# A change to a kernel

A Trainium2 kernel in Tile for eight cores. Each change is traced through the code before it is run; then its result is given, and at the end why.

## The inputs

From the reference program:

~~~python
D_MODEL = 2048
BATCH = 1
SEQ = 256
DEPTH = 1
ATTN_WIDTH = D_MODEL // 2
ATTN_HEAD_DIM = 128
N_ATTN_HEADS = ATTN_WIDTH // ATTN_HEAD_DIM
SSM_WIDTH = D_MODEL - ATTN_WIDTH
SSM_HEAD_DIM = 64
N_SSM_HEADS = SSM_WIDTH // SSM_HEAD_DIM
N_SSM_GROUPS = 2
SSM_HEADS_PER_GROUP = N_SSM_HEADS // N_SSM_GROUPS
D_STATE = 128
SSM_CONV = 4
SSM_CHUNK = 256
SSM_CONV_CH = SSM_WIDTH + 2 * N_SSM_GROUPS * D_STATE
MOBA_BLOCK = 256
MOBA_TOPK = 3
MOBA_Q_CHUNK = 32
REL_BUCKETS = 32
REL_MAX_DIST = 128
FFN_DIM = 5632
FFN_CONV = 3
IN_COLS = 3 * ATTN_WIDTH + 2 * SSM_WIDTH + 2 * N_SSM_GROUPS * D_STATE + N_SSM_HEADS
EPS = 1e-6
kernel_name = 'hymba_moba_ssd_convffn_adaln'
_drawn_inputs = setup_float32
def setup_float32(seed: int = 0) -> dict:
    key = jax.random.key(0)
    ks = jax.random.split(key, 24)
    f32 = jnp.float32
    nrm = lambda k, shape, sc: jax.random.normal(k, shape, f32) * sc
    dt0 = jnp.exp(jax.random.uniform(ks[10], (DEPTH, N_SSM_HEADS), f32)
                  * (math.log(0.1) - math.log(0.001)) + math.log(0.001))
    return {
        'x': nrm(ks[0], (BATCH, SEQ, D_MODEL), 1.0),
        'c': nrm(ks[1], (BATCH, D_MODEL), 1.0),
        'w_ada': nrm(ks[2], (DEPTH, D_MODEL, 6 * D_MODEL), 0.5 * D_MODEL ** -0.5),
        'b_ada': nrm(ks[3], (DEPTH, 6 * D_MODEL), 0.01),
        'norm_mix_g': 1.0 + nrm(ks[4], (DEPTH, D_MODEL), 0.05),
        'w_in': nrm(ks[5], (DEPTH, D_MODEL, IN_COLS), D_MODEL ** -0.5),
        'rel_bias': nrm(ks[6], (REL_BUCKETS, N_ATTN_HEADS), 0.2),
        'attn_norm_g': 1.0 + nrm(ks[7], (DEPTH, ATTN_WIDTH), 0.05),
        'conv_ssm_w': nrm(ks[8], (DEPTH, SSM_CONV, SSM_CONV_CH), SSM_CONV ** -0.5),
        'conv_ssm_b': nrm(ks[9], (DEPTH, SSM_CONV_CH), 0.01),
        'dt_bias': dt0 + jnp.log(-jnp.expm1(-dt0)),
        'a_log': jnp.log(jax.random.uniform(ks[11], (DEPTH, N_SSM_HEADS), f32, 1.0, 16.0)),
        'd_skip': 1.0 + nrm(ks[12], (DEPTH, N_SSM_HEADS), 0.1),
        'ssm_norm_g': 1.0 + nrm(ks[13], (DEPTH, SSM_WIDTH), 0.05),
        'w_out': nrm(ks[14], (DEPTH, ATTN_WIDTH + SSM_WIDTH, D_MODEL), (ATTN_WIDTH + SSM_WIDTH) ** -0.5),
        'norm_ffn_g': 1.0 + nrm(ks[15], (DEPTH, D_MODEL), 0.05),
        'w_up': nrm(ks[16], (DEPTH, D_MODEL, 2 * FFN_DIM), D_MODEL ** -0.5),
        'conv_ffn_w': nrm(ks[17], (DEPTH, FFN_CONV, 2 * FFN_DIM), FFN_CONV ** -0.5),
        'conv_ffn_b': nrm(ks[18], (DEPTH, 2 * FFN_DIM), 0.01),
        'w_down': nrm(ks[19], (DEPTH, FFN_DIM, D_MODEL), FFN_DIM ** -0.5),
        'final_norm_g': 1.0 + nrm(ks[20], (D_MODEL,), 0.05),
    }
def setup_float32(seed=0):
    import zlib
    import numpy as np
    out = dict(_drawn_inputs(seed))
    spreads = {}
    factors = {'b_ada': 3.818,
     'norm_mix_g': 3.261,
     'rel_bias': 2.914,
     'attn_norm_g': 5.412,
     'conv_ssm_b': 21.467,
     'd_skip': 111.785,
     'ssm_norm_g': 4.974,
     'norm_ffn_g': 3.674,
     'conv_ffn_b': 8.0}
    for name, (base, spread) in spreads.items():
        noise = np.random.default_rng([zlib.crc32(name.encode()), seed]).standard_normal(out[name].shape)
        drawn = base * np.exp(spread * noise) if base else spread * noise
        out[name] = __import__('jax').numpy.asarray(drawn.astype(out[name].dtype))
    for name, factor in factors.items():
        out[name] = (out[name] * factor).astype(out[name].dtype)
    return out
def setup_inputs():
    return {k: jnp.asarray(v).astype(jnp.bfloat16) for k, v in setup_float32(0).items()}
~~~

## The kernel

This version passes the check below.

~~~python
import math
import ml_dtypes
import numpy as np
import concourse.bass as bass
from concourse import mybir
BF = mybir.dt.bfloat16
F32 = mybir.dt.float32
AF = mybir.ActivationFunctionType
OP = mybir.AluOpType
AX = mybir.AxisListType
ET = mybir.EngineType
NEG = -1.0e30
EPS = 1e-6
D = 2048
S = 256
KT = 16
FF = 5632
FS = 704
GROUPS = [list(range(8))]
def input_shard_spec():
    c8 = ("core_a", "core_b", "hbm")
    c4 = ("core_b", "hbm")
    return {
        "norm_mix_g": (None, c8),
        "rel_bias": (None, c4),
        "attn_norm_g": (None, c4),
        "ssm_norm_g": (None, c4),
        "dt_bias": (None, c4),
        "a_log": (None, c4),
        "d_skip": (None, c4),
        "w_out": (None, None, c8),
        "norm_ffn_g": (None, c8),
        "w_down": (None, None, c8),
        "final_norm_g": (c8,),
    }
def _const_tables():
    i = np.arange(128)
    ident = np.eye(128, dtype=np.float32)
    flip = np.ascontiguousarray(ident[::-1])
    ones = np.ones((128, 128), np.float32)
    upper = (i[:, None] <= i[None, :]).astype(np.float32)
    big = np.concatenate([ident, flip, upper, ones, upper], axis=1)
    hot = np.zeros((33, 384), np.float32)
    m = np.arange(383)
    dist = 255 - m
    n = np.maximum(dist, 0)
    nf = np.maximum(n, 16).astype(np.float32)
    large = 16 + (np.log(nf / np.float32(16)) / np.float32(math.log(128 / 16)) * np.float32(16)).astype(np.int32)
    large = np.minimum(large, 31)
    bucket = np.where(n < 16, n, large)
    for j in range(383):
        if dist[j] >= 0:
            hot[bucket[j], j] = 1.0
        else:
            hot[32, j] = NEG
    selm = np.zeros((8, 4 * 128), np.float32)
    selm[0:4, 0:128] = 1.0 / 1024
    selm[4:6, 128:256] = 1.0 / 512
    selm[6:8, 256:384] = 1.0 / 512
    selm[:, 384:512] = 1.0 / 2048
    b = ml_dtypes.bfloat16
    return big.astype(b), hot.astype(b), selm.astype(b)
def kernel(tc, ins, outs):
    nc = tc.nc
    big_np, hot_np, sel_np = _const_tables()
    big_d = nc.inline_tensor(big_np, name="k_big")
    hot_d = nc.inline_tensor(hot_np, name="k_hot")
    sel_d = nc.inline_tensor(sel_np, name="k_sel")
    u_d = nc.dram_tensor("u_scratch", [2, 384], BF)
    x, c = ins["x"], ins["c"]
    w_ada, w_in, w_up = ins["w_ada"], ins["w_in"], ins["w_up"]
    w_out, w_down = ins["w_out"], ins["w_down"]
    pid = nc.partition_id()
    sync_dep = mybir.DependencyInfo(mybir.DependencyClass.Sync, mybir.DependencyReason.DATA)
    with (
        tc.sbuf_pool(name="sb", bufs=1) as sb,
        tc.psum_pool(name="ps", bufs=6) as psp,
        tc.psum_pool(name="acc", bufs=1) as accp,
    ):
        cnt = [0]
        def T(shape, dt=BF, name=None, tag=None, **kw):
            cnt[0] += 1
            nm = name or f"t{cnt[0]}"
            return sb.tile(shape, dt, name=nm, tag=tag or nm, **kw)
        def PS(dt=F32, name=None):
            cnt[0] += 1
            return psp.tile([128, 512 if dt == F32 else 1024], dt, name=name or f"p{cnt[0]}", tag="bank")
        dn = [accp.tile([128, 512], F32, name=f"dn{i}") for i in range(2)]
        def busy(n):
            for _ in range(n):
                nc.tensor.matmul(dn[1][:, 0:512], ident, big[:, 0:512], start=True, stop=True)
        def spin(n):
            for _ in range(n):
                nc.tensor.matmul(dn[1][:, 0:1], ident, big[:, 0:1], start=True, stop=True)
        weights = []
        def wload(out, in_, eng=None, depth=4):
            i = (eng or nc.sync).dma_start(out=out, in_=in_)
            if depth and len(weights) >= depth:
                tc.add_manual_dep(i.ins, weights[-depth].ins.name, sync_dep, reason="pace")
            weights.append(i)
            return i
        c_sb = T([16, 128], name="c_sb")
        nc.scalar.dma_start(out=c_sb[:], in_=c[0, :].rearrange("(k p) -> k p", p=128))
        big = T([128, 640], name="big")
        nc.scalar.dma_start(out=big[:], in_=big_d[:, :])
        ident = big[:, 0:128]
        flip = big[:, 128:256]
        upper = big[:, 256:384]
        ones = big[:, 384:512]
        tri_full = big[:, 256:512]
        gmask = big[:, 256:640]
        ada_src = w_ada[0].rearrange("(k p) (n c) -> p k n c", p=128, c=D)
        ada = {}
        def load_ada(kind, depth, parts=range(4), after=None):
            if kind not in ada:
                ada[kind] = T([128, KT, 256], name=f"ada{kind}", tag="ada" if kind != 5 else "H", bufs=3 if kind != 5 else 2)
            t = ada[kind]
            for h in parts:
                i = wload(t[:, 4 * h : 4 * h + 4, :], ada_src[:, 4 * h : 4 * h + 4, kind, bass.ds(pid * 256, 256)], depth=depth)
                if after is not None and h == parts[0]:
                    tc.add_manual_dep(i.ins, after.ins.name, sync_dep, reason="leave the DMA queues to the exchange")
        x_sb = T([128, 2, D], name="x_sb", tag="x0")
        for i in range(2):
            nc.sync.dma_start(out=x_sb[:, i, :], in_=x[0, 128 * i : 128 * i + 128, :])
        load_ada(1, 0)
        rows1 = T([16, 128], name="rows1")
        nc.sync.dma_start(
            out=rows1[0:12, :],
            in_=ins["b_ada"][0].rearrange("(n c) -> n c", c=D)[:, bass.ds(pid * 256, 256)].rearrange("n (i p) -> n i p", p=128),
        )
        nc.sync.dma_start(out=rows1[12:14, :], in_=ins["norm_mix_g"][0].rearrange("(i p) -> i p", p=128))
        nc.sync.dma_start(out=rows1[14:16, :], in_=ins["norm_ffn_g"][0].rearrange("(i p) -> i p", p=128))
        load_ada(0, 0)
        a = pid // 4
        arm_index = {e: 1 - a for e in (ET.PE, ET.Activation, ET.DVE)}
        j4 = pid % 4
        g2 = j4 // 2
        w_in_t = w_in[0].rearrange("(k p) c -> p k c", p=128)
        win = T([128, KT, 768], name="win", tag="A")
        wdt = T([128, KT, 4], name="wdt")
        off = [
            pid * 256 + a * 2048,
            pid * 256 + a * 2048 + 1024,
            nc.s_assert_within((1 - a) * (j4 * 256) + a * (g2 * 128 + 3072) + 2048, 2048, 5248, skip_runtime_bounds_check_because="pid is in range(8)"),
            nc.s_assert_within((1 - a) * (j4 * 256) + a * (g2 * 128 + 3200) + 2176, 2176, 5504, skip_runtime_bounds_check_because="pid is in range(8)"),
        ]
        wid = [256, 256, 128, 128]
        pos = [0, 256, 512, 640]
        def load_win(s_, after=None, parts=range(4)):
            kk = KT // 4
            for h in parts:
                i = wload(
                    win[:, kk * h : kk * h + kk, pos[s_] : pos[s_] + wid[s_]],
                    w_in_t[:, kk * h : kk * h + kk, bass.ds(off[s_], wid[s_])],
                )
                if after is not None and h == parts[0]:
                    tc.add_manual_dep(i.ins, after.ins.name, sync_dep, reason="leave the DMA queues to the exchange")
        load_win(0, parts=range(2))
        hot = T([33, 384], name="hot")
        rel = T([33, 2], name="rel")
        nc.gpsimd.memset(rel[:], 1.0)
        nc.gpsimd.dma_start(out=hot[:], in_=hot_d[:, :])
        nc.gpsimd.dma_start(out=rel[0:32, :], in_=ins["rel_bias"][:, :])
        rows2 = T([24, 128], name="rows2")
        cw = ins["conv_ssm_w"][0]
        cb = ins["conv_ssm_b"]
        nc.gpsimd.dma_start(out=rows2[0:8, :], in_=cw[:, bass.ds(j4 * 256, 256)].rearrange("t (i p) -> t i p", p=128))
        nc.gpsimd.dma_start(out=rows2[8:12, :], in_=cw[:, bass.ds(g2 * 128 + 1024, 128)])
        nc.gpsimd.dma_start(out=rows2[12:16, :], in_=cw[:, bass.ds(g2 * 128 + 1280, 128)])
        nc.gpsimd.dma_start(out=rows2[16:18, :], in_=cb[0:1, bass.ds(j4 * 256, 256)].rearrange("o (i p) -> (o i) p", p=128))
        nc.gpsimd.dma_start(out=rows2[18:19, :], in_=cb[0:1, bass.ds(g2 * 128 + 1024, 128)])
        nc.gpsimd.dma_start(out=rows2[19:20, :], in_=cb[0:1, bass.ds(g2 * 128 + 1280, 128)])
        nc.gpsimd.dma_start(out=rows2[20:22, :], in_=ins["attn_norm_g"][0].rearrange("(i p) -> i p", p=128))
        nc.gpsimd.dma_start(out=rows2[22:24, :], in_=ins["ssm_norm_g"][0].rearrange("(i p) -> i p", p=128))
        hv = T([128, 3, 4], name="hv")
        for i, nm in enumerate(("dt_bias", "a_log", "d_skip")):
            nc.gpsimd.dma_start(out=hv[:, i, :], in_=bass.AP(ins[nm], 0, [[0, 128], [1, 4]]))
        xo = T([128, 2, 256], name="xo")
        nc.gpsimd.dma_start(out=xo[:], in_=x[0].rearrange("(i p) d -> p i d", p=128)[:, :, bass.ds(pid * 256, 256)])
        nc.gpsimd.dma_start(out=wdt[:], in_=w_in_t[:, :, bass.ds(j4 * 4 + 5632, 4)])
        def columns(rows, n, name, dt=F32):
            p = PS(BF)
            nc.tensor.transpose(p[:, 0:n], rows[0:n, :], ident[0:n, 0:n])
            t = T([128, n], dt, name=name)
            nc.vector.tensor_copy(t[:], p[:, 0:n])
            return t
        def mod_dots(kind):
            p = PS()
            for i in range(2):
                for k in range(KT):
                    nc.tensor.matmul(p[:, i : i + 1], ada[kind][:, k, 128 * i : 128 * i + 128], sc[:, k : k + 1], start=(k == 0), stop=(k == KT - 1))
            return p
        def mod_vec(kind):
            p = mod_dots(kind)
            t = T([128, 2], F32, name=f"mod{kind}")
            nc.vector.tensor_tensor(t[:], p[:, 0:2], v1[:, 2 * kind : 2 * kind + 2], op=OP.add)
            return t
        def gather(dst, src, pattern):
            with tc.collective(replica_groups=GROUPS, shared_outs=[dst], sems=1) as cc:
                (recv,) = cc.sems
                inc = cc.remote_dma_broadcast_einops(dst, src, remote_sem=recv, repeat=pattern)
                cc.wait_inc(recv, inc, acquire=[dst])
        mark_t = T([128, 1], F32, name="mark_t")
        def gathers(*triples, marked=None, waits=()):
            mark = None
            with tc.collective(replica_groups=GROUPS, shared_outs=[t[0] for t in triples], sems=len(triples)) as cc:
                incs = []
                waited = 0
                for n, (d, s_, p_) in enumerate(triples):
                    incs.append(cc.remote_dma_broadcast_einops(d, s_, remote_sem=cc.sems[n], repeat=p_, sizes={"q": 4} if "q" in p_ else None))
                    if n == marked:
                        mark = tc.keep_in_program_order(nc.gpsimd.memset(mark_t[:], 0.0))
                    ready = len(triples) if n == len(triples) - 1 else waits[n] if waits else 0
                    for m in range(waited, ready):
                        cc.wait_inc(cc.sems[m], incs[m], acquire=[triples[m][0]])
                    waited = max(waited, ready)
            return mark
        sc = T([128, 16], name="sc")
        ce = T([128, 16], F32, name="ce")
        gs = T([128, 2, 2], F32, name="gs")
        gsa = T([128, 8, 2, 2], F32, name="gsa")
        junk = T([128, D], name="junk", tag="wo")
        ss = T([128, 2], F32, name="ss")
        rs = T([128, 2], F32, name="rs")
        eps_t = T([128, 1], F32, name="eps_t")
        xT = T([128, KT, S], name="xT", tag="H", bufs=2)
        hT = T([128, KT, S], name="hT", tag="H", bufs=2)
        scr = T([128, 8 * 2 * 258], name="scr", tag="E2")
        dg = scr[:, 0:2048].rearrange("p (i c) -> p i c", i=16)
        u_sb = T([2, 384], name="u_sb")
        bias_r = T([128, 2, 256], name="bias_r")
        xoT = T([128, 2, S], name="xoT")
        pad = T([128, 4, 4 + S], name="pad")
        identf = T([128, 128], F32, name="identf")
        with tc.manual_schedule(engines={ET.PE, ET.Activation, ET.DVE, ET.Pool}):
            nc.vector.memset(eps_t[:], EPS)
            nc.gpsimd.memset(pad[:], 0.0)
            nc.gpsimd.tensor_copy(identf[:], ident)
            nc.scalar.preload_act_table_set("natural_log_exp_and_others")
            pc = PS(BF)
            nc.tensor.transpose(pc[:, 0:16], c_sb[:], ident[0:16, 0:16])
            nc.scalar.activation(ce[:], pc[:, 0:16], AF.Exp, scale=-1.0)
            nc.vector.tensor_scalar(ce[:], ce[:], 1.0, None, op0=OP.add)
            nc.vector.reciprocal(ce[:], ce[:])
            nc.vector.tensor_tensor(sc[:], ce[:], pc[:, 0:16], op=OP.mult)
            spin(48)
            busy(12)
            for i in range(2):
                nc.scalar.activation(junk[:], x_sb[:, i, :], AF.Square, accum_out=ss[:, i : i + 1])
                nc.scalar.activation(rs[:, i : i + 1], ss[:, i : i + 1], AF.Ln, bias=eps_t[:], scale=1.0 / D)
                nc.scalar.activation(rs[:, i : i + 1], rs[:, i : i + 1], AF.Exp, scale=-0.5)
                nc.vector.tensor_scalar(x_sb[:, i, :], x_sb[:, i, :], rs[:, i : i + 1], None, op0=OP.mult)
            v1 = columns(rows1, 16, "v1")
            m1 = mod_vec(1)
            nc.vector.scalar_tensor_tensor(gs[:, 0, :], m1[:], 1.0, v1[:, 12:14], op0=OP.add, op1=OP.mult)
            def turn_x(q):
                p = PS(BF)
                for kk in range(4):
                    for i in range(2):
                        k = 4 * q + kk
                        nc.tensor.transpose(p[:, 256 * kk + 128 * i : 256 * kk + 128 * i + 128], x_sb[:, i, 128 * k : 128 * k + 128], ident)
                dst = xT[:, 4 * q : 4 * q + 4, :].rearrange("p k t -> p (k t)")
                if q % 2:
                    nc.vector.tensor_copy(dst, p[:])
                else:
                    nc.scalar.copy(dst, p[:])
            def shift_dots(k0, k1):
                for k in range(k0, k1):
                    for i in range(2):
                        nc.tensor.matmul(p0[i][:, 0:1], ada[0][:, k, 128 * i : 128 * i + 128], sc[:, k : k + 1], start=(k == 0), stop=(k == KT - 1))
            turn_x(0)
            turn_x(1)
            p0 = [PS() for i in range(2)]
            turn_x(2)
            shift_dots(0, 8)
            turn_x(3)
            shift_dots(8, KT)
            for i in range(2):
                gs_done = nc.vector.tensor_tensor(gs[:, 1, i : i + 1], p0[i][:, 0:1], v1[:, i : i + 1], op=OP.add)
            load_win(0, gs_done, parts=(2, 3))
            load_win(2)
            load_win(3)
            load_win(1)
            v2 = columns(rows2, 24, "v2")
            pu = PS()
            nc.tensor.matmul(pu[0:2, 0:384], rel[:], hot[:], start=True, stop=True)
            nc.vector.tensor_copy(u_sb[:], pu[0:2, 0:384])
            gather(gsa[:], gs[:], "R p a b -> S p R a b")
            nc.gpsimd.dma_start(out=u_d[:, :], in_=u_sb[:])
            busy(4)
            for k in range(KT):
                s1 = gsa[:, k // 2, 0, k % 2 : k % 2 + 1]
                s2 = gsa[:, k // 2, 1, k % 2 : k % 2 + 1]
                if k % 3 == 2:
                    nc.scalar.activation(hT[:, k, :], xT[:, k, :], AF.Identity, bias=s2, scale=s1)
                else:
                    nc.vector.tensor_scalar(hT[:, k, :], xT[:, k, :], s1, s2, op0=OP.mult, op1=OP.add)
            for i in range(8):
                nc.gpsimd.tensor_scalar(dg[:, i, :], ident, v2[:, i : i + 1], None, op0=OP.mult)
            nc.gpsimd.dma_start(out=bias_r[:], in_=bass.AP(u_d, 0, [[1, 128], [384, 2], [1, 256]]))
            for i in range(8, 16):
                nc.gpsimd.tensor_scalar(dg[:, i, :], ident, v2[:, i : i + 1], None, op0=OP.mult)
            sel = T([8, 512], name="sel")
            nc.gpsimd.dma_start(out=sel[:], in_=sel_d[:, :])
            rows3 = T([44, 128], name="rows3")
            fw = ins["conv_ffn_w"][0].rearrange("t (g c) -> t g c", c=FF)
            fb = ins["conv_ffn_b"].rearrange("t (g c) -> t g c", c=FF)
            for g in range(2):
                nc.gpsimd.dma_start(out=rows3[15 * g : 15 * g + 15, :], in_=fw[:, g, bass.ds(pid * FS, 640)].rearrange("t (i p) -> t i p", p=128))
                nc.gpsimd.dma_start(out=rows3[33 + 5 * g : 38 + 5 * g, :], in_=fb[0, g : g + 1, bass.ds(pid * FS, 640)].rearrange("o (i p) -> (o i) p", p=128))
            nc.gpsimd.dma_start(out=rows3[30:33, :].rearrange("t (g c) -> t g c", g=2), in_=fw[:, :, bass.ds(pid * FS + 640, 64)])
            nc.gpsimd.dma_start(out=rows3[43:44, :].rearrange("t (g c) -> t g c", g=2), in_=fb[:, :, bass.ds(pid * FS + 640, 64)])
            fin_g = T([128, 256], name="fin_g")
            nc.gpsimd.dma_start(out=fin_g[:], in_=bass.AP(ins["final_norm_g"], 0, [[0, 128], [1, 256]]))
        load_ada(2, 4)
        load_ada(4, 4)
        load_ada(3, 4)
        wo = T([128, KT, 256], name="wo", tag="wo")
        def load_out(h, after=None):
            i = wload(wo[:, 4 * h : 4 * h + 4, :], w_out[0].rearrange("(k p) c -> p k c", p=128)[:, 4 * h : 4 * h + 4, :])
            if after is not None:
                tc.add_manual_dep(i.ins, after.ins.name, sync_dep, reason="leave the DMA queues to the exchange")
        load_out(0)
        load_out(1)
        load_out(2)
        load_out(3)
        wu = T([128, KT, 2, FS], name="wu")
        wu_src = w_up[0].rearrange("(k p) (g c) -> p k g c", p=128, c=FF)
        def load_up(c0, c1, after=None, first=0, parts=range(8)):
            for g in range(2):
                for kq in range(4):
                    if 4 * g + kq not in parts:
                        continue
                    i = wload(wu[:, 4 * kq : 4 * kq + 4, g, c0:c1], wu_src[:, 4 * kq : 4 * kq + 4, g, bass.ds(pid * FS + c0, c1 - c0)])
                    if after is not None and 4 * g + kq == first:
                        tc.add_manual_dep(i.ins, after.ins.name, sync_dep, reason="leave the DMA queues to the exchange")
        pay1 = [T([128, S], name=f"pay1_{h}") for h in range(2)]
        st1 = T([1, 2, S], name="st1")
        def proj(p, c0, w=128, o0=0):
            for k in range(KT):
                nc.tensor.matmul(p[:, o0 : o0 + S], win[:, k, c0 : c0 + w], hT[:, k, :], start=(k == 0), stop=(k == KT - 1))
        def hilo(dst, p):
            nc.scalar.copy(dst[:, 0, :], p)
            return nc.vector.tensor_tensor(dst[:, 1, :], p, dst[:, 0, :], op=OP.subtract)
        mods = {k: T([128, 2], F32, name=f"mod{k}") for k in (2, 3, 4, 5)}
        def mod_add(kind, p):
            nc.vector.tensor_tensor(mods[kind][:], p[:, 0:2], v1[:, 2 * kind : 2 * kind + 2], op=OP.add)
        def turn_xo():
            pxo = PS(BF)
            for dt_ in range(2):
                for i in range(2):
                    nc.tensor.transpose(pxo[:, 256 * dt_ + 128 * i : 256 * dt_ + 128 * i + 128], xo[:, i, 128 * dt_ : 128 * dt_ + 128], ident)
            return pxo
        def copy_xo(pxo):
            nc.vector.tensor_copy(xoT[:].rearrange("p a t -> p (a t)"), pxo[:, 0:512])
        def attn_arm():
            qk = T([128, 4, S], name="qk")
            v_sb = T([128, 2, 256], name="v_sb")
            sq = T([128, 2, S], name="sqa")
            mx = T([128, 4], F32, name="mx")
            sm = T([128, 4], F32, name="sm")
            prs = [T([128, 384], name=f"pr{h}") for h in range(2)]
            pTs = [T([128, 384], name=f"pT{h}") for h in range(2)]
            spans = ((0, 256), (256, 384))
            def qk_proj(m):
                p = PS()
                proj(p, 128 * m)
                if m < 2:
                    nc.scalar.activation(qk[:, m, :], p[:, 0:S], AF.Identity, scale=128.0**-0.5)
                else:
                    nc.vector.tensor_copy(qk[:, m, :], p[:, 0:S])
            def logits(h):
                ps_ = PS()
                nc.tensor.matmul(ps_[:, 0:256], flip, bias_r[:, h, :], start=True, stop=False)
                nc.tensor.matmul(ps_[:, 0:256], qk[:, h, 128:256], qk[:, 2 + h, :], start=False, stop=True)
                nc.tensor.matmul(ps_[:, 256:384], flip, bias_r[:, h, 128:256], start=True, stop=False)
                nc.tensor.matmul(ps_[:, 256:384], qk[:, h, 0:128], qk[:, 2 + h, 0:128], start=False, stop=True)
                for i, (lo, hi) in enumerate(spans):
                    n = 2 * h + i
                    nc.vector.tensor_reduce(mx[:, n : n + 1], ps_[:, lo:hi], axis=AX.X, op=OP.max, negate=True)
                    nc.scalar.activation(prs[h][:, lo:hi], ps_[:, lo:hi], AF.Exp, bias=mx[:, n : n + 1], accum_out=sm[:, n : n + 1])
            def norm(h):
                nc.vector.reciprocal(sm[:, 2 * h : 2 * h + 2], sm[:, 2 * h : 2 * h + 2])
                for i, (lo, hi) in enumerate(spans):
                    nc.vector.tensor_scalar(prs[h][:, lo:hi], prs[h][:, lo:hi], sm[:, 2 * h + i : 2 * h + i + 1], None, op0=OP.mult)
            def vproj(i):
                p = PS()
                for k in range(KT):
                    nc.tensor.matmul(p[:, 0:256], hT[:, k, 128 * i : 128 * i + 128], win[:, k, 512:768], start=(k == 0), stop=(k == KT - 1))
                nc.scalar.copy(v_sb[:, i, :], p[:, 0:256])
            def turn(h):
                pt = PS(BF)
                nc.tensor.transpose(pt[:, 0:128], prs[h][:, 256:384], ident)
                nc.tensor.transpose(pt[:, 128:256], prs[h][:, 0:128], ident)
                nc.tensor.transpose(pt[:, 256:384], prs[h][:, 128:256], ident)
                nc.vector.tensor_copy(pTs[h][:], pt[:, 0:384])
            def pv(h):
                po = PS()
                nc.tensor.matmul(po[:, 0:256], v_sb[:, 0, 128 * h : 128 * h + 128], pTs[h][:, 0:256], start=True, stop=False)
                nc.tensor.matmul(po[:, 128:256], v_sb[:, 1, 128 * h : 128 * h + 128], pTs[h][:, 256:384], start=False, stop=True)
                nc.scalar.activation(sq[:, h, :], po[:, 0:256], AF.Square)
                nc.vector.tensor_scalar(pay1[h][:], po[:, 0:256], v2[:, 20 + h : 21 + h], None, op0=OP.mult)
                nc.tensor.matmul(pstat[0:1, 0:256], ones[:, 0:1], sq[:, h, :], start=(h == 0), stop=(h == 1))
            qk_proj(0)
            qk_proj(1)
            vproj(0)
            vproj(1)
            qk_proj(2)
            logits(0)
            qk_proj(3)
            logits(1)
            norm(0)
            norm(1)
            mod_add(2, mod_dots(2))
            mod_add(4, mod_dots(4))
            pstat = PS()
            turn(0)
            turn(1)
            pv(0)
            pv(1)
            hilo(st1, pstat[0:1, 0:256])
            mod_add(3, mod_dots(3))
            copy_xo(turn_xo())
            busy(14)
            for _ in range(2):
                nc.vector.memset(sm[:, 0:1], 0.0)
        def ssm_arm():
            dsk = T([128, 2], F32, name="dsk")
            ea = T([128, 4], F32, name="ea")
            nc.scalar.activation(ea[:], hv[:, 1, :], AF.Exp)
            vd = T([128, 2, 4], F32, name="vd")
            va = T([128, 2, 4], F32, name="va")
            dtv = T([128, 2, 4], F32, name="dtv")
            adt = T([128, 2, 4], F32, name="adt")
            ah = T([128, 2, 4], name="ah")
            al = T([128, 2, 4], name="al")
            xbc = T([128, 4, S], name="xbc")
            def conv_in(m, c0):
                p = PS()
                proj(p, c0)
                nc.vector.tensor_copy(pad[:, m, 4 : 4 + S], p[:, 0:S])
            def conv(m):
                p2 = PS()
                for t in range(4):
                    nc.tensor.matmul(p2[:, 0:S], dg[:, (2 * t + m if m < 2 else 4 * m + t), :], pad[:, m, 1 + t : 1 + t + S], start=(t == 0), stop=(t == 3))
                nc.scalar.activation(xbc[:, m, :], p2[:, 0:S], AF.Silu, bias=v2[:, 16 + m : 17 + m])
            conv_in(0, 0)
            pd4 = PS()
            for k in range(KT):
                nc.tensor.matmul(pd4[0:4, 0:S], wdt[:, k, :], hT[:, k, :], start=(k == 0), stop=(k == KT - 1))
            d4 = T([4, S], F32, name="d4")
            nc.scalar.copy(d4[:], pd4[0:4, 0:S])
            conv_in(1, 128)
            pd = PS()
            for i in range(2):
                nc.tensor.transpose(pd[:, 4 * i : 4 * i + 4], d4[:, 128 * i : 128 * i + 128], identf[0:4, 0:4])
            for i in range(2):
                nc.vector.tensor_tensor(vd[:, i, :], pd[:, 4 * i : 4 * i + 4], hv[:, 0, :], op=OP.add)
            nc.scalar.activation(va[:], vd[:], AF.Abs)
            nc.scalar.activation(va[:], va[:], AF.Exp, scale=-1.0)
            nc.scalar.activation(va[:], va[:], AF.Ln, bias=1.0)
            for h in range(4):
                nc.vector.tensor_copy(dsk[64 * (h % 2) : 64 * (h % 2) + 64, h // 2 : h // 2 + 1], hv[64 * (h % 2) : 64 * (h % 2) + 64, 2, h : h + 1])
            nc.vector.scalar_tensor_tensor(dtv[:], vd[:], 0.0, va[:], op0=OP.max, op1=OP.add)
            for i in range(2):
                nc.vector.scalar_tensor_tensor(adt[:, i, :], dtv[:, i, :], -1.0, ea[:], op0=OP.mult, op1=OP.mult)
            nc.vector.tensor_copy(ah[:], adt[:])
            nc.vector.tensor_tensor(al[:], adt[:], ah[:], op=OP.subtract)
            ab = scr[:, 2048:4096].rearrange("p (q i h c) -> p q i h c", q=2, i=2, h=4)
            for q_, srcq in enumerate((ah, al)):
                for i in range(2):
                    nc.vector.tensor_copy(ab[:, q_, i], srcq[:, i, :].unsqueeze(2).to_broadcast([128, 4, 128]))
            conv_in(2, 512)
            conv_in(3, 640)
            pa = PS()
            for q_, srcq in enumerate((ah, al)):
                nc.tensor.matmul(pa[:, 0:4], upper, srcq[:, 0, :], start=(q_ == 0), stop=(q_ == 1))
            for q_, srcq in enumerate((ah, al)):
                nc.tensor.matmul(pa[:, 4:8], ones, srcq[:, 0, :], start=(q_ == 0), stop=False)
                nc.tensor.matmul(pa[:, 4:8], upper, srcq[:, 1, :], start=False, stop=(q_ == 1))
            acs = T([128, 8], F32, name="acs")
            nc.vector.tensor_copy(acs[:], pa[:, 0:8])
            Lt = []
            for h in range(4):
                pe_ = PS()
                for q_ in range(2):
                    nc.tensor.matmul(pe_[:, 0:256], ab[:, q_, 0, h, :], tri_full, start=(q_ == 0), stop=False)
                    nc.tensor.matmul(pe_[:, 128:256], ab[:, q_, 1, h, :], upper, start=False, stop=(q_ == 1))
                e = T([128, 384], F32, name=f"le{h}", tag="le", bufs=2)
                nc.vector.tensor_scalar(e[:, 0:256], pe_[:, 0:256], acs[:, h : h + 1], 0.0, op0=OP.subtract, op1=OP.min)
                nc.vector.tensor_scalar(e[:, 256:384], pe_[:, 128:256], acs[:, 4 + h : 5 + h], 0.0, op0=OP.subtract, op1=OP.min)
                L = T([128, 384], name=f"L{h}")
                nc.scalar.activation(L[:], e[:], AF.Exp)
                Lt.append(L)
            conv(0)
            conv(1)
            conv(2)
            conv(3)
            zs = T([128, 2, S], name="zs")
            X = T([128, 2, 4, 64], name="X")
            sq = T([128, 2, S], name="sqs")
            ys = [T([128, S], F32, name=f"y{m}") for m in range(2)]
            pstat = PS()
            def zproj(m):
                p = PS()
                proj(p, 256 + 128 * m)
                nc.scalar.activation(zs[:, m, :], p[:, 0:S], AF.Silu)
            def tokens(m):
                px = PS(BF)
                for i in range(2):
                    nc.tensor.transpose(px[:, 128 * i : 128 * i + 128], xbc[:, m, 128 * i : 128 * i + 128], ident)
                nc.vector.tensor_tensor(
                    X[:, :, 2 * m : 2 * m + 2, :], px[:, 0:256].rearrange("p (i h d) -> p i h d", i=2, h=2),
                    dtv[:, :, 2 * m : 2 * m + 2].unsqueeze(3).to_broadcast([128, 2, 2, 64]), op=OP.mult,
                )
            def mix(m):
                py = PS()
                for hh in range(2):
                    h = 2 * m + hh
                    o = py[64 * hh : 64 * hh + 64, :]
                    nc.tensor.matmul(o[:, 0:256], X[:, 0, h, :], Lt[h][:, 0:256], start=True, stop=False)
                    nc.tensor.matmul(o[:, 128:256], X[:, 1, h, :], Lt[h][:, 256:384], start=False, stop=True)
                nc.vector.scalar_tensor_tensor(ys[m][:], xbc[:, m, :], dsk[:, m : m + 1], py[:, 0:256], op0=OP.mult, op1=OP.add)
            def finish():
                for m in range(2):
                    nc.vector.tensor_tensor(ys[m][:], ys[m][:], zs[:, m, :], op=OP.mult)
                    nc.scalar.activation(sq[:, m, :], ys[m][:], AF.Square)
                for m in range(2):
                    nc.vector.tensor_scalar(pay1[m][:], ys[m][:], v2[:, 22 + m : 23 + m], None, op0=OP.mult)
            def stat(m):
                nc.tensor.matmul(pstat[0:1, 0:256], ones[:, 0:1], sq[:, m, :], start=(m == 0), stop=(m == 1))
            zproj(0)
            tokens(0)
            tokens(1)
            pg = PS()
            nc.tensor.matmul(pg[:, 0:256], xbc[:, 2, 0:128], xbc[:, 3, :], start=True, stop=True)
            nc.tensor.matmul(pg[:, 256:384], xbc[:, 2, 128:256], xbc[:, 3, 128:256], start=True, stop=True)
            G = T([128, 384], name="G")
            nc.vector.tensor_tensor(G[:], pg[:, 0:384], gmask, op=OP.mult)
            for h in range(4):
                nc.vector.tensor_tensor(Lt[h][:], Lt[h][:], G[:], op=OP.mult)
            zproj(1)
            mix(0)
            mix(1)
            finish()
            p2_ = mod_dots(2)
            p4_ = mod_dots(4)
            p3_ = mod_dots(3)
            pxo = turn_xo()
            stat(0)
            stat(1)
            hilo(st1, pstat[0:1, 0:256])
            mod_add(2, p2_)
            mod_add(4, p4_)
            mod_add(3, p3_)
            copy_xo(pxo)
            busy(14)
            nc.scalar.preload_act_table_set("natural_log_exp_and_others")
        with tc.manual_schedule(engines={ET.PE, ET.Activation, ET.DVE}):
            for arm in tc.Switch(arm_index, 2):
                if arm == 1:
                    attn_arm()
                else:
                    ssm_arm()
        ev1 = [T([128, 8, S], name=f"ev1_{h}", tag=f"x{h}") for h in range(2)]
        sv1 = T([8, 2, S], name="sv1")
        sent = gathers(
            (ev1[0][:], pay1[0][:], "R p t -> S p R t"),
            (ev1[1][:], pay1[1][:], "R p t -> S p R t"),
            (sv1[:], st1[:], "R p a t -> S (R p) a t"),
            marked=2,
        )
        mid = tc.manual_schedule(engines={ET.PE, ET.Activation, ET.DVE})
        mid.__enter__()
        gate_m, scale_f, shift_f = mods[2], mods[4], mods[3]
        gsf = T([128, 2], F32, name="gsf")
        nc.vector.scalar_tensor_tensor(gsf[:], scale_f[:], 1.0, v1[:, 14:16], op0=OP.add, op1=OP.mult)
        load_ada(5, 4, range(4), sent)
        load_up(0, 256, parts=range(5))
        xog = T([128, 2, S], F32, name="xog")
        for i in range(2):
            nc.vector.tensor_scalar(xog[:, i, :], xoT[:, i, :], gsf[:, i : i + 1], None, op0=OP.mult)
        def sum_stat(p, n, sv):
            for q_ in range(2):
                nc.tensor.matmul(p, sel[:, 128 * n : 128 * n + 128], sv[:, q_, :], start=(q_ == 0), stop=(q_ == 1))
        def rstd(dst, p):
            nc.scalar.activation(dst, p, AF.Ln, bias=eps_t[:])
            nc.scalar.activation(dst, dst, AF.Exp, scale=-0.5)
        x1 = T([128, 2, S], F32, name="x1")
        pay2 = [T([128, 258], name=f"pay2_{i}") for i in range(2)]
        st2 = T([1, 2, S], name="st2")
        sq2 = T([128, 2, S], name="sq2", tag="sqa")
        for i in range(2):
            nc.vector.tensor_copy(pay2[i][:, 256:258], shift_f[:, i : i + 1].to_broadcast([128, 2]))
        lnv = T([128, 2, S], F32, name="lnv")
        ln0 = T([128, S], F32, name="ln0", tag="v_sb")
        ratio = T([128, 2, S], name="ratio", tag="X")
        R0 = T([128, S], F32, name="R0", tag="bias_r")
        pp = [PS() for i in range(2)]
        def out_mm(r0, r1, i, first, last):
            ks = [(r, h) for h in range(2) for r in range(r0, r1)]
            for q_, (r, h) in enumerate(ks):
                nc.tensor.matmul(
                    pp[i][:, 0:S], wo[:, 2 * r + h, 128 * i : 128 * i + 128], ev1[h][:, r, :],
                    start=(first and q_ == 0), stop=(last and q_ == len(ks) - 1),
                )
        pr0 = PS()
        sum_stat(pr0[:, 0:256], 0, sv1)
        pr1 = PS()
        for g in range(2):
            sum_stat(pr1[:, 256 * g : 256 * g + 256], 1 + g, sv1)
        nc.scalar.activation(ln0[:], pr0[:, 0:256], AF.Ln, bias=eps_t[:])
        for g in range(2):
            nc.scalar.activation(lnv[:, g, :], pr1[:, 256 * g : 256 * g + 256], AF.Ln, bias=eps_t[:])
            nc.vector.tensor_tensor(lnv[:, g, :], lnv[:, g, :], ln0[:], op=OP.subtract)
        for g in range(2):
            nc.scalar.activation(ratio[:, g, :], lnv[:, g, :], AF.Exp, scale=-0.5)
        nc.scalar.activation(R0[:], ln0[:], AF.Exp, scale=-0.5)
        for i in range(2):
            out_mm(0, 4, i, True, False)
        for g in range(2):
            for h in range(2):
                pair = ev1[h][:, 4 + 2 * g : 6 + 2 * g, :]
                nc.vector.tensor_tensor(pair, pair, ratio[:, g : g + 1, :].to_broadcast([128, 2, S]), op=OP.mult)
            for i in range(2):
                out_mm(4 + 2 * g, 6 + 2 * g, i, False, g == 1)
        tm = T([128, 2, S], F32, name="tm", tag="qk")
        for i in range(2):
            x1_near = nc.vector.scalar_tensor_tensor(tm[:, i, :], pp[i][:, 0:S], gate_m[:, i : i + 1], R0[:], op0=OP.mult, op1=OP.mult)
            nc.vector.scalar_tensor_tensor(pay2[i][:, 0:S], tm[:, i, :], gsf[:, i : i + 1], xog[:, i, :], op0=OP.mult, op1=OP.add)
        for i in range(2):
            nc.vector.tensor_tensor(x1[:, i, :], tm[:, i, :], xoT[:, i, :], op=OP.add)
            nc.scalar.activation(sq2[:, i, :], x1[:, i, :], AF.Square)
        v3 = columns(rows3, 44, "v3")
        def tap(t, idx):
            j = 15 * (idx // 5) + 5 * t + idx % 5 if idx < 10 else 30 + t
            return v3[:, j : j + 1]
        wsum = T([128, 11], F32, name="wsum")
        for g0, st_ in ((0, 0), (5, 15)):
            nc.vector.tensor_tensor(wsum[:, g0 : g0 + 5], v3[:, st_ : st_ + 5], v3[:, st_ + 5 : st_ + 10], op=OP.add)
            nc.vector.tensor_tensor(wsum[:, g0 : g0 + 5], wsum[:, g0 : g0 + 5], v3[:, st_ + 10 : st_ + 15], op=OP.add)
        nc.vector.tensor_tensor(wsum[:, 10:11], v3[:, 30:31], v3[:, 31:32], op=OP.add)
        nc.vector.tensor_tensor(wsum[:, 10:11], wsum[:, 10:11], v3[:, 32:33], op=OP.add)
        p5_ = mod_dots(5)
        busy(6)
        pst2 = PS()
        for i in range(2):
            nc.tensor.matmul(pst2[0:1, 0:S], ones[:, 0:1], sq2[:, i, :], start=(i == 0), stop=(i == 1))
        hilo(st2, pst2[0:1, 0:S])
        x1t = T([128, 2, 256], F32, name="x1t", tag="xbc")
        def turn_x1():
            for tt in range(2):
                px1 = PS()
                for i in range(2):
                    nc.tensor.transpose(px1[:, 128 * i : 128 * i + 128], x1[:, i, 128 * tt : 128 * tt + 128], identf[:])
                nc.scalar.copy(x1t[:, tt, :], px1[:, 0:256])
        gfb = T([128, 256], F32, name="gfb", tag="zs")
        gds = [T([128, 128], name=f"gd{g}") for g in range(2)]
        mod_add(5, p5_)
        for g in range(2):
            nc.vector.tensor_scalar(gds[g][:], ident, mods[5][:, g : g + 1], None, op0=OP.mult)
        ev2 = [T([128, 8, 258], name=f"ev2_{i}", tag=f"E{2 + i}") for i in range(2)]
        sv2 = T([8, 2, S], name="sv2")
        sent = gathers(
            (ev2[0][:], pay2[0][:], "R p t -> S p R t"),
            (ev2[1][:], pay2[1][:], "R p t -> S p R t"),
            (sv2[:], st2[:], "R p a t -> S (R p) a t"),
            marked=1,
            waits=(0, 2),
        )
        mid.__exit__(None, None, None)
        load_up(0, 256, sent, 5, parts=range(5, 8))
        load_up(256, 704)
        wd = T([128, 8, 6, 256], name="wd", tag="A")
        wd_src = w_down[0].rearrange("(r f) c -> f r c", r=8)
        for i in range(5):
            for rh in range(2):
                wload(wd[:, 4 * rh : 4 * rh + 4, i, :], wd_src[128 * i : 128 * i + 128, 4 * rh : 4 * rh + 4, :])
        for r in range(8):
            wload(wd[16 * r : 16 * r + 16, 0:4, 5, :], w_down[0, FS * r + 640 : FS * r + 704, :].rearrange("(q p) c -> p q c", q=4))
        Rf = T([128, S], F32, name="Rf")
        wm = T([128, KT, 2, 64], name="wm")
        def up_tile(idx):
            p = PS()
            for q_ in range(KT):
                h, r = q_ // 8, q_ % 8
                k = 2 * r + h
                if idx == 0 and q_ == 8:
                    turn_x1()
                if idx < 5:
                    lhs = wu[:, k, 0, 128 * idx : 128 * idx + 128]
                elif idx < 10:
                    lhs = wu[:, k, 1, 128 * (idx - 5) : 128 * (idx - 5) + 128]
                else:
                    lhs = wm[:, k, :, :].rearrange("p g c -> p (g c)")
                nc.tensor.matmul(p[:, 0:257], lhs, ev2[h][:, r, 0:257], start=(q_ == 0), stop=(q_ == KT - 1))
            return p
        def conv_tile(n, idx, p):
            u = T([128, 4 + S], name=f"u{n}", tag="u", bufs=4)
            nc.vector.tensor_scalar(u[:, 2:4], p[:, 256:257].to_broadcast([128, 2]), -1.0, None, op0=OP.mult)
            bia = T([128, 1], F32, name=f"bia{n}", tag="bia", bufs=4)
            nc.vector.scalar_tensor_tensor(bia[:], p[:, 256:257], wsum[:, idx : idx + 1], v3[:, 33 + idx : 34 + idx], op0=OP.mult, op1=OP.add)
            nc.vector.tensor_tensor(u[:, 4 : 4 + S], p[:, 0:S], Rf[:], op=OP.mult)
            o = T([128, S], name=f"cv{n}", tag="cv", bufs=4)
            if n < 10:
                nc.scalar.activation(o[:], u[:, 4 : 4 + S], AF.Identity, bias=bia[:], scale=tap(2, idx))
            else:
                nc.vector.tensor_scalar(o[:], u[:, 4 : 4 + S], tap(2, idx), bia[:], op0=OP.mult, op1=OP.add)
            nc.vector.scalar_tensor_tensor(o[:], u[:, 3 : 3 + S], tap(1, idx), o[:], op0=OP.mult, op1=OP.add)
            nc.vector.scalar_tensor_tensor(o[:], u[:, 2 : 2 + S], tap(0, idx), o[:], op0=OP.mult, op1=OP.add)
            return o
        evs = {}
        block = []
        n_up = 0
        for j_, i in enumerate(range(6)):
            at = T([128, S], name=f"at{i}", tag=f"L{i}" if i < 4 else None)
            sg = T([128, S], name=f"sg{i}", tag="sg", bufs=2)
            if j_ % 2 == 0:
                evp = T([128, 2, 8, S], name=f"ev3_{j_}", tag="H" if j_ < 4 else "ev3", bufs=2 if j_ < 4 else 1)
            ev = evp[:, j_ % 2]
            if i < 5:
                pg_ = up_tile(i) if i not in (1, 3) else pg_next
                if i == 2:
                    pg_next = up_tile(3)
                pv_ = up_tile(5 + i)
                if i == 0:
                    pg_next = up_tile(1)
                    prf = PS()
                    sum_stat(prf[:, 0:256], 3, sv2)
                    rstd(Rf[:], prf[:, 0:256])
                    tc.keep_in_program_order(nc.scalar.preload_act_table(AF.Silu))
                og = conv_tile(n_up, i, pg_)
                ov = conv_tile(n_up + 1, 5 + i, pv_)
                if i == 1:
                    for g in range(2):
                        tc.keep_in_program_order(nc.scalar.copy(wm[:, :, g, :], wu[:, :, g, 640:704]))
                n_up += 2
                nc.scalar.activation(sg[:], og[:], AF.Silu)
                nc.vector.tensor_tensor(at[:], sg[:], ov[:], op=OP.mult)
            else:
                om = conv_tile(n_up, 10, up_tile(10))
                n_up += 1
                vv = T([64, S], name="vlow")
                nc.vector.tensor_copy(vv[:], om[64:128, :])
                nc.scalar.activation(sg[0:64, :], om[0:64, :], AF.Silu)
                nc.vector.tensor_tensor(at[0:64, :], sg[0:64, :], vv[:], op=OP.mult)
            evs[i] = ev
            if i < 5:
                block.append((ev, at[:], "R p t -> S p R t"))
            else:
                block.append((ev[:, 0:4, :], at[0:64, :], "R (q p) t -> S (R p) q t"))
        with tc.manual_schedule(engines={ET.Pool}):
            gathers(*block, waits=(0, 0, 0, 3, 3))
        tc.keep_in_program_order(nc.scalar.preload_act_table_set("natural_log_exp_and_others"))
        order = (0, 1, 2, 3, 4, 5)
        def down(tt, tiles):
            for i in tiles:
                ev = evs[i]
                n_ = 8 if i < 5 else 4
                for r in range(n_):
                    nc.tensor.matmul(
                        dn[tt][:, 0:256], ev[:, r, 128 * tt : 128 * tt + 128], wd[:, r, i, :],
                        start=(i == 0 and r == 0), stop=(i == order[-1] and r == n_ - 1),
                    )
        with tc.manual_schedule(engines={ET.PE, ET.DVE}):
            down(0, order[:3])
            pgf = PS()
            for g in range(2):
                nc.tensor.matmul(pgf[:, 128 * g : 128 * g + 128], ones, gds[g][:], start=True, stop=True)
            nc.vector.tensor_copy(gfb[:], pgf[:, 0:256])
            down(1, order[:2])
            down(0, order[3:])
            down(1, order[2:])
        ot = T([128, 2, 8, 256], name="ot", tag="wo")
        pay4, ev4, st4, stat4, sf = [], [], [], [], []
        for tt in range(2):
            pay4.append(T([128, 256], name=f"pay4_{tt}"))
            ev4.append(T([128, 8, 256], name=f"ev4_{tt}", tag=f"x{tt}"))
            st4.append(T([128, 8], F32, name=f"st4_{tt}"))
            stat4.append(T([128, 1], F32, name=f"stat4_{tt}"))
            sf.append(T([128, 1], F32, name=f"sf{tt}"))
        def residual(tt):
            jk = T([128, 256], name=f"jk{tt}")
            x2 = T([128, 256], F32, name=f"x2_{tt}", tag=f"y{tt}")
            nc.vector.tensor_tensor(x2[:], dn[tt][:, 0:256], gfb[:], op=OP.mult)
            nc.vector.tensor_tensor(x2[:], x2[:], x1t[:, tt, :], op=OP.add)
            nc.vector.tensor_tensor(pay4[tt][:], x2[:], fin_g[:], op=OP.mult)
            nc.scalar.activation(jk[:], x2[:], AF.Square, accum_out=stat4[tt][:])
        def exchange(tt, spans):
            gathers(
                (st4[tt][:], stat4[tt][:], "R p a -> S p (R a)"),
                *[(ev4[tt][lo:hi], pay4[tt][lo:hi, :], "R p t -> S p R t") for lo, hi in spans],
            )
        def last_rstd(tt):
            nc.vector.tensor_reduce(sf[tt][:], st4[tt][:], axis=AX.X, op=OP.add)
            nc.scalar.activation(sf[tt][:], sf[tt][:], AF.Ln, bias=eps_t[:], scale=1.0 / D)
            nc.scalar.activation(sf[tt][:], sf[tt][:], AF.Exp, scale=-0.5)
        def scale_dve(tt, lo, hi):
            nc.vector.tensor_scalar(ot[lo:hi, tt, 0:6, :], ev4[tt][lo:hi, 0:6, :], sf[tt][lo:hi], None, op0=OP.mult)
        def scale_act(tt, lo, hi):
            nc.scalar.activation(ot[lo:hi, tt, 6:8, :], ev4[tt][lo:hi, 6:8, :], AF.Identity, scale=sf[tt][lo:hi])
        def store(tt, lo, hi):
            nc.sync.dma_start(out=outs[0][0, 128 * tt + lo : 128 * tt + hi, :], in_=ot[lo:hi, tt].rearrange("p r d -> p (r d)"))
        halves = ((0, 64), (64, 128))
        with tc.manual_schedule(engines={ET.DVE, ET.Activation}):
            residual(0)
            exchange(0, ((0, 128),))
            last_rstd(0)
            scale_act(0, 0, 128)
            residual(1)
            scale_dve(0, 0, 128)
            exchange(1, halves)
            store(0, 0, 128)
            last_rstd(1)
            for lo, hi in halves:
                scale_dve(1, lo, hi)
                scale_act(1, lo, hi)
                store(1, lo, hi)
~~~

## The check

Each version is built for the chip and then run in the instruction-level simulator with its race detector on. The run must end, and the outputs must be finite and agree with the reference within bounds. A version can fail by a data race, a semaphore race, a deadlock, NaN or inf, wrong values, a read of memory that it has not written, or a refusal by the build. The simulator fills memory that was never written with NaN and refuses most reads of bytes that still belong to an earlier tile. Tile gives a tile its slot at its first write; tiles of one tag take their slots in the order in which the code first writes them, while other ready work may be reordered; a deadlock over slots is found when the kernel is built. The race detector takes semaphore waits and drains, with what follows from them, as order. Queue order serves between TensorE's matmuls and transposes, except in the row-tile case below; on another engine it does not order a compute instruction's write after an earlier compute instruction's read, whatever the distance. It also counts as data races, when nothing orders them, two engines on one PSUM bank and 32-partition quadrant, reads included; two matmuls from different row tiles of one tiling mode into one bank and quadrant; and two Pool instructions in which different Q7 cores both read or both write the same 16 partitions, the cores being counted from each operand's start partition. A wait on an engine's compute instruction covers its earlier compute instructions. Most reads of SBUF or PSUM bytes last written under another tensor's name are refused, padding included.

## Change 1, to the kernel above

~~~diff
--- before.py
+++ after.py
@@ -731,9 +731,6 @@
                     tc.keep_in_program_order(nc.scalar.preload_act_table(AF.Silu))
                 og = conv_tile(n_up, i, pg_)
                 ov = conv_tile(n_up + 1, 5 + i, pv_)
-                if i == 1:
-                    for g in range(2):
-                        tc.keep_in_program_order(nc.scalar.copy(wm[:, :, g, :], wu[:, :, g, 640:704]))
                 n_up += 2
                 nc.scalar.activation(sg[:], og[:], AF.Silu)
                 nc.vector.tensor_tensor(at[:], sg[:], ov[:], op=OP.mult)
@@ -750,6 +747,8 @@
             else:
                 block.append((ev[:, 0:4, :], at[0:64, :], "R (q p) t -> S (R p) q t"))
         with tc.manual_schedule(engines={ET.Pool}):
+            for g in range(2):
+                nc.gpsimd.tensor_copy(wm[:, :, g, :], wu[:, :, g, 640:704])
             gathers(*block, waits=(0, 0, 0, 3, 3))
         tc.keep_in_program_order(nc.scalar.preload_act_table_set("natural_log_exp_and_others"))
         order = (0, 1, 2, 3, 4, 5)
~~~

### Trace

1. Hunk 1 deletes, inside the six-trip FFN loop at `i == 1`, the two `nc.scalar.copy(wm[:, :, g, :], wu[:, :, g, 640:704])`, each wrapped in `tc.keep_in_program_order`. Hunk 2 adds, after that loop and inside `with tc.manual_schedule(engines={ET.Pool})`, two `nc.gpsimd.tensor_copy` of the same slices, before `gathers(*block, waits=(0, 0, 0, 3, 3))`. Touched: tile `wm` [128,16,2,64] bf16, source `wu`, the ACT and Pool queues. No tag, shape, PSUM tile or semaphore count is altered.

2. Operand legality of the added copies. For g=0 the source is `wu[:, :, 0, 640:704]`, which is [128,16,64] with inner step 1, row length FS = 704, so columns 640..703 are the last 64 in bounds. The destination `wm[:, :, 0, :]` is also [128,16,64]. Both are SBUF bf16, and `T` allocates from the `sb` pool. The Trainium skill bars GpSimd only from PSUM and lists `tensor_copy` among its operations, so the operands are legal. For g=1 the figures repeat with the second half of `wu`.

3. Source bytes. `load_up(256, 704)` is issued before the loop and writes columns 256..703 of both g halves over kq 0..3. The copies come later in the code than these loads and Tile tracks the read after write, so `wu` holds data when Pool reads it.

4. Who writes `wm` before its first read? The creation is `wm = T([128, KT, 2, 64], name="wm")`, with its own tag and one slot. Before the change the only writes were the two scalar copies on trip i=1. The read is in `up_tile(idx)`: the else branch `lhs = wm[:, k, :, :].rearrange("p g c -> p (g c)")`, taken for idx 10. The loop is run by hand next.

5. Trip i=0: `up_tile(0)`, `up_tile(5)`, `up_tile(1)`; no read of `wm`. Trip i=1: `pg_next` and `up_tile(6)`; formerly the copies followed here, now nothing does. Trip i=2: `up_tile(2)`, `up_tile(3)`, `up_tile(7)`. Trip i=3: `pg_next`, `up_tile(8)`. Trip i=4: `up_tile(4)`, `up_tile(9)`. Trip i=5: `om = conv_tile(n_up, 10, up_tile(10))`, which issues 16 matmuls with `wm[:, k]` as stationary operand, q_ 0 to 15, k = 2r+h covering 0..15. Only after this trip does the Python code leave the loop and reach the Pool block that writes `wm`.

6. Could the scheduler still place the Pool copy ahead of those matmuls? Dependencies are recorded per instruction in the order the code issues them. When the 16 matmuls are recorded, `wm` has no earlier writer, so they receive no read-after-write edge. When the copies are recorded, the matmuls are earlier readers of the same bytes, so the copies receive a write-after-read edge and must follow them. Reordering of ready work therefore cannot close the gap; it is enforced in the wrong direction.

7. Does the order form a cycle instead? Pool waits on the idx-10 matmuls, then copies, then runs the gathers. The matmuls need `ev2`, `wu`-independent `wm`, and a PSUM `bank` slot. Those come from the earlier exchange and from DVE/ACT work in `conv_tile`, none of which waits on the later Pool copies. The down projection waits on the gathers and stands after. No cycle shows among these instructions; only all FFN exchanges are held back behind tile 10.

8. Slot of `wm`. A tile receives its slot at its first write, which is now the Pool copy. The matmuls in trip 5 thus read a tile that has not been written, and may not even have been placed. Whatever address is resolved, the bytes were never written under the name `wm`: either fresh NaN or bytes belonging to another tile. The printed lines do not show whether the builder itself objects to such a read.

9. Pool neighbours. The two copies write disjoint g slices and read disjoint g slices of all partitions; each Q7 core serves its own 16 partitions in both, so no cross-core overlap arises. The removed ACT copies leave `tc.keep_in_program_order(nc.scalar.preload_act_table(AF.Silu))` and the later Silu work intact; their function tables are not affected by a lost copy.

10. Weighing: the unwritten read in `up_tile(10)` is certain on every schedule and comes before any output. NaN in `om`, then in `at[0:64]` and the output, would be its consequence, and a builder refusal of the unplaced tile is the other possible face. The forecast is a read of memory that was never written, met at the sixth trip's matmuls.

Verdict before the run: it reads memory that it has not written, or goes out of bounds (chance of passing: 3 in 100).

### Result

The version read memory that it had not written, or went out of bounds.

~~~text
concourse.bass_interp.WorkerFailure: Worker process crashed during simulation: 1 (exit code 1), 2 (exit code 1), 3 (exit code 1), 4 (exit code 1), 5 (exit code 1), 6 (exit code 1), 7 (exit code 1), 8 (exit code 1)
Worker 1 raised RuntimeError: Attempt to read data for sbuf tensor wm_1377 (id: 115) accessed memory that's uninitialized
(The other workers' errors are in this exception's `raised`, and on stderr.)
~~~

## Trying a fix

Steps 4 to 6 found this fault: the message's sbuf tensor wm_1377 is `wm`, read by `up_tile(10)` before the added Pool copies. A repair must record both copies before trip 5. The old place at `i == 1` does so while keeping them on Pool.

~~~diff
--- before.py
+++ after.py
@@ -732,4 +732,7 @@
                 og = conv_tile(n_up, i, pg_)
                 ov = conv_tile(n_up + 1, 5 + i, pv_)
+                if i == 1:
+                    for g in range(2):
+                        tc.keep_in_program_order(nc.gpsimd.tensor_copy(wm[:, :, g, :], wu[:, :, g, 640:704]))
                 n_up += 2
                 nc.scalar.activation(sg[:], og[:], AF.Silu)
@@ -748,6 +751,4 @@
                 block.append((ev[:, 0:4, :], at[0:64, :], "R (q p) t -> S (R p) q t"))
         with tc.manual_schedule(engines={ET.Pool}):
-            for g in range(2):
-                nc.gpsimd.tensor_copy(wm[:, :, g, :], wu[:, :, g, 640:704])
             gathers(*block, waits=(0, 0, 0, 3, 3))
         tc.keep_in_program_order(nc.scalar.preload_act_table_set("natural_log_exp_and_others"))
~~~

The copies now write both g halves before trip 5, so the 16 matmuls of `up_tile(10)` wait for them. On Pool they stand after the `ev2` exchange, whose `sent` holds back part of the `wu` loads, and before that of `block`, so no cycle is expected. Tile sizes and tags stay the same. The remaining risk is a scheduling conflict between the pinned Pool copies and the later manual block; it looks small. Chance of passing: 92 in 100.

The patched version passed the check.

The run confirms that both `wm` copies can stay on Pool once they are issued at `i == 1`; the patched version was not run on a chip. This cures the fault. It gives up the change's late placement just before `gathers(*block, waits=(0, 0, 0, 3, 3))`. Another place would be the start of trip 5, before `up_tile(10)`: the copies must be issued before that call, not before the whole trip as was said ahead of the run. No run tested whether `tc.keep_in_program_order` is needed on the copies.

## Why change 1 failed

Tile derives dependencies from the access history in the order the code issues accesses: a read gets an edge only to writers already recorded, and a write recorded later must follow that read. Before the change, the two `nc.scalar.copy` lines at `i == 1` were issued ahead of tile 10 and gave its matmuls their writer. The engine is not the cause.

A chip would be harmed: by the code's own order, tile 10 would be multiplied by whatever those SBUF bytes held, giving wrong FFN results without an error. That is not run.

The trace in hindsight. The forecast was right, by the real cause. Steps 4 to 6 decided it and hold. Step 8 left open whether the builder itself would object; the result settles that the build went through and the simulator stopped at the read, with the uninitialized face rather than another tile's bytes. The NaN consequence in step 10 was not reached. The patched version passed with the copies still on Pool, which bears out that their place in the code, and not the engine, was at fault.

To carry over. When a change moves a write of a tile to another place in a Tile kernel, find the first read in issue order that needs its bytes and check that the write is still issued before it; a write issued later becomes a write after read, and no scheduling brings it forward.
